# A change to a kernel

A Trainium2 kernel in raw Bass. Each change is traced through the code before it is run; then its result is given, and at the end why.

## The inputs

From the reference program:

~~~python
D_MODEL = 1024
BATCH = 1
SEQ = 512
DEPTH = 1
MLSTM_HEADS = 4
MLSTM_HEAD_DIM = D_MODEL // 8
MLSTM_WIDTH = MLSTM_HEADS * MLSTM_HEAD_DIM
HGRN_HEADS = 4
HGRN_HEAD_DIM = D_MODEL // 8
HGRN_WIDTH = HGRN_HEADS * HGRN_HEAD_DIM
MIX_WIDTH = MLSTM_WIDTH + HGRN_WIDTH
CONV_WIDTH = 4
MLSTM_CHUNK = 64
HGRN_CHUNK = 16
D_FF = ((8 * D_MODEL // 3 + 255) // 256) * 256
FFN_RESIDUAL_WEIGHT = 0.5
EPS = 1e-6
N_MOD = 9
M_NEG = -1e30
PROJ_SPLITS = [MLSTM_WIDTH, MLSTM_WIDTH, MLSTM_WIDTH, MLSTM_WIDTH, 2 * MLSTM_HEADS,
               HGRN_WIDTH, HGRN_WIDTH, HGRN_WIDTH, HGRN_WIDTH]
PROJ_WIDTH = sum(PROJ_SPLITS)
PROJ_IDX = list(np.cumsum(PROJ_SPLITS)[:-1])
DEPTH_2 = 2
GRID_W = 64
N_MIXERS = 2
NA_HEADS = 16
NA_HEAD_DIM = D_MODEL // NA_HEADS
NA_KH = 8
NA_KW = 16
DA_HEADS = 8
DA_HEAD_DIM = D_MODEL // (2 * DA_HEADS)
Q_BLOCK = 128
T5_BUCKETS = 32
T5_MAX_DIST = 128
D_FF_2 = 2816
CONV_WIDTH_2 = 3
PLE_DIM = 256
N_NORMS = 5
N_A_LAYERS = (DEPTH_2 + 1) // 2
def setup_inputs(seed=0):
    out = dict(first_inputs(seed))
    for name, value in second_inputs(seed + 1).items():
        if name != "x":
            out[name + "_2"] = value
    return out
def setup_inputs(seed=0):
    import zlib
    import numpy as np
    out = dict(_drawn_inputs(seed))
    spreads = {}
    factors = {'ffn1_pre_g': 4.535,
     'ffn1_post_g': 5.387,
     'mlstm_conv_b': 37.939,
     'hgrn_norm_g': 13.445,
     'ffn2_pre_g': 4.961,
     'ffn2_post_g': 6.058,
     't5_table_2': 8.0,
     'ffn_conv_b_2': 3.868,
     'mlstm_norm_g': 4.097,
     'da_subln_g_2': 7.377,
     'hgrn_lb_logits': 3.153}
    for name, (base, spread) in spreads.items():
        noise = np.random.default_rng([zlib.crc32(name.encode()), seed]).standard_normal(out[name].shape)
        drawn = base * np.exp(spread * noise) if base else spread * noise
        out[name] = __import__('jax').numpy.asarray(drawn.astype(out[name].dtype))
    for name, factor in factors.items():
        out[name] = (out[name] * factor).astype(out[name].dtype)
    return out
~~~

## The kernel

This version passes the check below. Parts that the changes do not touch are left out, as marked.

~~~python
from contextlib import ExitStack
import numpy as np
import concourse.bass as bass
from concourse import mybir
F32 = mybir.dt.float32
F32R = mybir.dt.float32r
U8 = mybir.dt.uint8
ALU = mybir.AluOpType
ACT = mybir.ActivationFunctionType
P = 128
D = 1024
S = 512
KT = D // P
# ... lines 14 to 58 left out
def build(nc, A, out):
    ctx = ExitStack()
    with ctx:
# ... lines 62 to 195 left out
        ms_ready = sem("ms_ready")
        rstd_ready = sem("rstd_ready")
# ... lines 198 to 220 left out
        mb_mm = sem("mb_mm")
        warg = sem("warg")
        wexp = sem("wexp")
        wdiag = sem("wdiag")
        sc_mm = sem("sc_mm")
        s_ready = sem("s_ready")
        nd_mm = sem("nd_mm")
        mt_mm = sem("mt_mm")
        em_ready = sem("em_ready")
        lv_d = sem("lv_d")
        lv_e = sem("lv_e")
        lv_m = sem("lv_m")
        lv_p = sem("lv_p")
        lv_c = sem("lv_c")
        ho_ready = sem("ho_ready")
        hsq = sem("hsq")
        hmm = sem("hmm")
        hr_ready = sem("hr_ready")
        ho2_ready = sem("ho2_ready")
        o_hi = sem("o_hi")
        o_ready = sem("o_ready")
        mask_sel = sem("mask_sel")
        mask_mm = sem("mask_mm")
        mask_ready = sem("mask_ready")
        rpb_out = sem("rpb_out")
        nhank_in = [sem("nhank_in0"), sem("nhank_in1")]
        rpb_skew_out = sem("rpb_skew_out")
        rows_skew_out = sem("rows_skew_out")
        nbias_ready = sem("nbias_ready")
        av_in = sem("av_in")
        na_s = sem("na_s")
        na_m = sem("na_m")
        na_e = sem("na_e")
        na_p = sem("na_p")
        na_t = sem("na_t")
        na_c = sem("na_c")
        na_o = sem("na_o")
        dbias_in = [sem("dbias_in0"), sem("dbias_in1")]
        qk_hi = sem("qk_hi")
        qk_lo = sem("qk_lo")
        da_s = sem("da_s")
        da_m = sem("da_m")
        da_e = sem("da_e")
        da_p = sem("da_p")
        da_t = sem("da_t")
        da_c = sem("da_c")
        da_o = sem("da_o")
        p_in = sem("p_in")
        ph_ready = sem("ph_ready")
        pl_ready = sem("pl_ready")
        pg_ready = sem("pg_ready")
        proj_mm = sem("proj_mm")
        lev_ready = sem("lev_ready")
        pw_in = sem("pw_in")
        pw_hi = sem("pw_hi")
        pw_lo = sem("pw_lo")
        proj_out = sem("proj_out")
        pproj_in = sem("pproj_in")
        dve_sem = sem("dve_steps")
        act_sem = sem("act_steps")
        out_sem = sem("out_sem")
        W = {n: A[n][0] for n in ("ffn1_w_gate", "ffn1_w_up", "ffn1_w_down", "w_in", "w_out", "ffn2_w_gate",
                                  "ffn2_w_up", "ffn2_w_down", "na_w_qkv_2", "na_w_o_2", "da_w_qkv_2", "da_w_o_2")}
        def cols(w, c0, n=UC):
            return w[:, bass.ds(c0, n)].rearrange("(k p) n -> p k n", p=P)
        PS = G + X
        units = []
        UB = {}
        BB = {}
        TB = {}
        BANK = []
        ORD = []
        def phase(name, n_units, tiles, banks=None):
            UB[name], BB[name], TB[name] = len(units), 2 * len(units), len(BANK)
            units.extend([(name, i) for i in range(n_units)])
            for i in range(tiles):
                b = banks[i % len(banks)] if banks else (BANK[-1] + 1) % 4 if BANK else 0
                ORD.append(BANK.count(b))
                BANK.append(b)
        N_FFN_U = 2 * J + 4 * len(CHUNKS)
# ... lines 301 to 310 stand in the diff
            phase(f"ao{layer}", 4, 8, (0, 1, 4, 5, 2, 3, 0, 1))
            phase(f"ffn{2 + layer}", N_FFN_U, N_FFN_T)
            phase(f"gate{layer}", 4, 8, (0, 1, 2, 3))
        NU = len(units)
        NB = 2 * NU
        GATE = [lambda c: cols(W["ffn1_w_gate"], c), lambda c: cols(W["ffn2_w_gate"], c),
                lambda c: cols(A["ffn_w_in_2"][0], c), lambda c: cols(A["ffn_w_in_2"][1], c)]
        UP = [lambda c: cols(W["ffn1_w_up"], c), lambda c: cols(W["ffn2_w_up"], c),
              lambda c: cols(A["ffn_w_in_2"][0], c + F), lambda c: cols(A["ffn_w_in_2"][1], c + F)]
        DOWN = [W["ffn1_w_down"], W["ffn2_w_down"], A["ffn_w_out_2"][0], A["ffn_w_out_2"][1]]
        MIX = (("hf", 0), ("hq", 0), ("hi", 0), ("q", 0), ("v", 0), ("k", 0), ("if", 0), ("hf", 1), ("hq", 1),
               ("q", 1), ("k", 1), ("hi", 1), ("v", 1), ("hg", 0), ("hg", 1), ("mo", 0), ("mo", 1))
        GATE_UNIT = MIX.index(("if", 0))
        MIX_COL = {"q": 0, "k": 512, "v": 1024, "mo": 1536, "if": 2048, "hq": 2056, "hf": 2568,
                   "hi": 3080, "hg": 3592}
        QKV = [(kind, g) for g in range(4) for kind in range(3)]
        TAP_ORDER = [2 * half + t + (NH if kind == "k" else 0) for kind, half in MIX if kind in "qk" for t in range(2)]
        def mix_tile(i, t):
            return TB["mix"] + 2 * i + t - (1 if i > GATE_UNIT else 0)
        def mix_of(kind, x):
            i = MIX.index((kind, x // 2))
            return mix_tile(i, x % 2)
        HEADS = (("H", 0), ("H", 1), ("M", 0), ("M", 1), ("H", 2), ("H", 3), ("M", 2), ("M", 3))
        SLOTS = []
        FIN = {}
        for z, (kind, x) in enumerate(HEADS):
            for i in range(LEVELS + 1 if kind == "H" else TT + 1):
                SLOTS.append((z, kind, x, i))
            for f, behind in enumerate((0, 1, 2, 3) if z < 7 else (0, 1, 1, 2)):
                FIN.setdefault(len(SLOTS) + behind, []).append((z, kind, x, f))
        SLOTS += 4 * [(8, "", 0, 0)]
        BESIDE = [b for b in range(6, 34) if b != 13]
        BATCHES = (14, 24, 39, 49)
        def mix_steps(s):
            if s > 53:
                return 2 if s < 60 else 4 if s == 60 else 3 if s == 61 else 0
            if s == 53:
                return 1
            return (4 if SLOTS[s][1] == "H" else 3) + (4 if s - 1 in BATCHES else 0)
        MIX_DONE = [sum(mix_steps(u) for u in range(s)) for s in range(len(SLOTS))]
        def blocks_behind(s):
            ended = [b for n, b in enumerate(BESIDE) if s and MIX_DONE[s - 1] < 8 * (n + 1) <= MIX_DONE[s]]
            return [(BB["mix"] + b, *MIX[b // 2], b % 2, mix_tile(b // 2, b % 2)) for b in ended]
        GATE_SLOT = {51: ("H", 0), 52: ("H", 1), 53: ("H", 2), 54: ("H", 3), 55: ("M", 0), 56: ("M", 1),
                     58: ("M", 2), 62: ("M", 3)}
        O_ORDER = list(GATE_SLOT.values())
        def o_tile(kind, x):
            return x if kind == "M" else NH + x
        def silu_hg(x):
            return mqk[:, (0, 1, 4, 5)[x], :]
        def unit_dma(n):
            name, i = units[n]
            slot = raw[:, n % 2, :]
            full = slot.rearrange("p (k n) -> p k n", n=UC)
            if name.startswith("ffn"):
                f = int(name[3:])
                if i < 2 * J:
                    return full, (UP if i % 2 else GATE)[f](i // 2 * UC)
                q, (k0, kn) = (i - 2 * J) // 3, CHUNKS[(i - 2 * J) % 3]
                return full[:, 0:kn, :], cols(DOWN[f][k0 * P:(k0 + kn) * P, :], q * UC)
            if name == "mix":
                kind, half = MIX[i]
                if kind == "if":
                    return full[:, :, 0:4], cols(W["w_in"], MIX_COL[kind], 4)
                return full, cols(W["w_in"], MIX_COL[kind] + half * UC)
            if name == "mixo":
                return full, cols(W["w_out"], i * UC)
            layer = int(name[-1])
            if name.startswith("qkv"):
                return full, cols(W[("na", "da")[layer] + "_w_qkv_2"], QKV[i][0] * D + QKV[i][1] * UC)
            if name.startswith("ao"):
                return full, cols(W[("na", "da")[layer] + "_w_o_2"], i * UC)
            return full, cols(A["ple_w_gate_2"][layer], i * UC)
        def half_parts(hh):
            n, t = divmod(hh, 2)
            name, i = units[n]
            s = hh % 4
            full = raw[:, n % 2, :].rearrange("p (k n) -> p k n", n=UC)
            if name == "mix" and i == GATE_UNIT and t:
                return full[:, 0:1, 0:4], lambda w: w[:, s, 0:1, 0:4]
# ... lines 391 to 437 left out
            return tile[:, n, :], qkh[:, 4 * (r // 2) + 2 * (i % 2) + r % 2, :], lower[:, n, :]
        def da_v(x):
            return x % 4 * P
        def f32(ap):
            return ap.bitcast(F32)
        def flat(ap):
            return ap.rearrange("p a s -> p (a s)")
        PHL = ((hidl[:, 4:6, :], hidl[:, 6:8, :]), (hidh[:, 8:10, :], hidh[:, 10:12, :]))
        PW = ((flat(mqk[:, 4:8, :]), flat(hidh[:, 0:4, :]), flat(hidl[:, 0:4, :])),
              (flat(att[:, :, :]), flat(hidl[:, 10:14, :]), flat(hidl[:, 18:22, :])))
        HALVES = (slice(0, D), slice(D, 2 * D))
        def pp(layer, t):
            return (mo, hg)[t // 4][:, t % 4, :] if layer == 0 else (hf, hv)[t // 4][:, t % 4, :]
        def head_bank(x):
            return X[0] if x < 2 * NH else G[3]
        def head_root(x):
            return R[:, :] if x < 2 * NH else B2[:, 0, 0:S]
        WIN = ((0, 192, 0), (64, 256, 192), (192, 256, 192), (320, 192, 448))
        def na_steps(s):
            return (4, 4, 3) if s < 5 else (4, 3, 3) if s < 11 else (3, 3, 3)
        NA_DONE = [sum(sum(na_steps(u)) for u in range(s)) for s in range(17)]
        NA_BLOCKS = [[x for x in range(6, 24) if NA_DONE[s] < 8 * (x - 5) <= NA_DONE[s + 1]] for s in range(16)]
        def da_steps(t):
            if t < 27:
                return (1, 2) if t % 4 == 1 else (2, 4)
            return ((2, 1), (2, 1), (1, 0), (2, 1), (2, 2), (1, 2), (3, 2))[t - 27]
        DA_DONE = [sum(sum(da_steps(u)) for u in range(t + 1)) for t in range(28)]
        DA_BLOCKS = {t: [x for x in range(6, 24) if 8 * (x - 5) <= DA_DONE[t] and (t == 0 or 8 * (x - 5) > DA_DONE[t - 1])]
                     for t in range(28)}
        def by_column(ap):
            return ap.rearrange("p (r c) -> p c r", c=64)
        def columns_of(ap):
            return ap.rearrange("p (c r) -> p c r", r=8)
        rows_dram = nc.dram_tensor("t5_rows", (8, BIAS_ROW), F32, kind="Internal").ap()
        rows_skew = nc.dram_tensor("t5_skew", (8, P, BIAS_ROW), F32, kind="Internal").ap()
        skew_dram = nc.dram_tensor("rpb_skew", (16 * 16, 8, 15 * 32), F32, kind="Internal").ap()
        rpb_dram = nc.dram_tensor("rpb_rows", (16, 16, 15, 32), F32, kind="Internal").ap()
        proj_dram = nc.dram_tensor("proj_rows", (2, P, KT, S), F32, kind="Internal").ap()
        block = ctx.enter_context(nc.Block())
        @block.sync
        def _(sp):
            ada = A["ada_w"][0].rearrange("(k p) n -> p k n", p=P)
            def load_ahead(i):
                sp.dma_start(ada_place(i).rearrange("p (k n) -> p k n", n=UC), ada[:, :, i * UC:(i + 1) * UC])\
                    .then_inc(ada_in[i], 16)
            def load(n):
                if n >= 2:
                    sp.wait_ge(lo, 2 * (n - 2) + 2)
                if units[n] == ("mix", GATE_UNIT):
                    full = raw[:, n % 2, :].rearrange("p (k n) -> p k n", n=UC)
                    sp.dma_start(full[:, :, 32:36], cols(W["w_in"], MIX_COL["if"] + 4, 4)).then_inc(fcols_in, 16)
                dst, src = unit_dma(n)
                sp.dma_start(dst, src).then_inc(loaded[n % 2], 16)
            def load_p(layer):
                sp.dma_start(p32[:, :, :], A["pT"][layer].rearrange("(k p) t -> p k t", p=P)).then_inc(p_in, 16)
            def load_pw(layer):
                sp.dma_start(PW[layer][0].rearrange("p (k n) -> p k n", n=D), cols(A["ple_w_proj_2"][layer], 0, D))\
                    .then_inc(pw_in, 16)
            def store_proj(layer):
                for t in range(KT):
                    evicted(sp, TB[f"proj{layer}"] + t)
                    sp.dma_start(proj_dram[layer, :, t, :], pp(layer, t)).then_inc(proj_out, 16)
            for i in (0, 4):
                load_ahead(i)
            load(0)
            load(1)
            for i in (1, 5, 2, 6, 3, 7):
                load_ahead(i)
            load(2)
            load_ahead(8)
            load(3)
            for i in (9, 11, 13, 15):
                load_ahead(i)
            sp.wait_ge(row_mm, 2)
            load_ahead(10)
            sp.wait_ge(msum_ready, ADA_FIRST)
            load_ahead(12)
            sp.wait_ge(row_mm, 3)
            load_ahead(14)
            for n in range(4, NU):
# ... lines 518 to 524 stand in the diff
                    sp.wait_ge(done, BB["ffn0"] + GU + 20)
                    load_pw(0)
                if n == UB["ffn1"]:
                    sp.wait_ge(nd_mm, 8)
                    load_pw(1)
                if n == UB["mix"] + 4:
                    store_proj(0)
                if n == UB["ffn1"] + 4:
                    store_proj(1)
                for layer in range(2):
                    if n == UB[f"gate{layer}"] + 1:
                        sp.wait_ge(done, BB[f"ffn{2 + layer}"] + GU + 20)
                        sp.wait_ge(proj_out, 16 * KT * (layer + 1))
                        sp.dma_start(pproj[:, :, :], proj_dram[layer]).then_inc(pproj_in, 16)
                load(n)
            for k in range(KT):
                sp.wait_ge(h_ready, H_END - KT + k + 1)
                sp.dma_start(out.rearrange("(k p) t -> p k t", p=P)[:, k, :], h[:, k, :]).then_inc(out_sem, 16)
            sp.wait_ge(out_sem, 16 * KT)
        @block.gpsimd
        def _(pool):
            nc.gpsimd.memset(ones[:, :], 1.0).then_inc(memset_done, 1)
            nc.gpsimd.memset(lamc[:, 4:5], EPS).then_inc(memset_done, 1)
            nc.gpsimd.memset(lamc[:, 5:6], 0.0).then_inc(memset_done, 1)
            nc.gpsimd.memset(ada_row[:, :], 0.0).then_inc(memset_done, 1)
            def na_v(g):
                if g == 0:
                    pool.wait_ge(mask_mm, 1)
                evicted(pool, TB["qkv0"] + 6 * g + 4)
                evicted(pool, TB["qkv0"] + 6 * g + 5)
                c = slice(g * UC, (g + 1) * UC)
                pool.dma_start(av[0:64, 0, c], staged[0:64, 0, :]).then_inc(av_in, 16)
                pool.dma_start(av[0:64, 1:4, c], staged[64:P, 0:3, :]).then_inc(av_in, 16)
                pool.dma_start(av[64:P, 1:4, c], staged[0:64, 1:4, :]).then_inc(av_in, 16)
                pool.dma_start(av_last[:, c], staged[64:P, 3, :]).then_inc(av_in, 16)
            def na_bands():
                pool.wait_ge(rpb_skew_out, 128)
                pool.wait_ge(done, BB["qkv0"])
                for p in range(8):
                    if p >= 2:
                        pool.wait_ge(nbias_ready, p - 1)
                    for m in range(2):
                        src = bass.AP(skew_dram.tensor, skew_dram.offset + (2 * p + m) * 16 * 8 * 480 + 7 * 32,
                                      [[8 * 480, 16], [480 - 32, 8], [1, UC]])
                        pool.dma_start(nhank[:, p % 2, m, :], src).then_inc(nhank_in[p % 2], 16)
                    if p % 2:
                        na_v(p // 2)
            def da_bands():
                pool.wait_ge(rows_skew_out, 16)
                pool.wait_ge(done, BB["qkv1"])
                for x in range(8):
                    if x >= 2:
                        pool.wait_ge(da_m, 8 * (x - 1))
                    src = bass.AP(rows_skew.tensor, rows_skew.offset + x * P * BIAS_ROW + P - 1,
                                  [[BIAS_ROW - 1, P], [1, NAB]])
                    pool.dma_start(dbias[:, x % 2, :], src).then_inc(dbias_in[x % 2], 16)
            def p_lower(layer):
                pool.wait_ge(ph_ready, layer + 1)
                ph, pl = PHL[layer]
                nc.gpsimd.tensor_tensor(flat(pl), flat(p32[:, :, :]), f32(flat(ph)), ALU.subtract)\
                    .then_inc(pl_ready, 1)
            def pw_lower(layer):
                if layer:
                    pool.wait_ge(mt_mm, NH)
                src, upper, lower = PW[layer]
                for i, c in enumerate(HALVES):
                    pool.wait_ge(pw_hi, 2 * layer + i + 1)
                    nc.gpsimd.tensor_tensor(lower[:, c], src[:, c], f32(upper[:, c]), ALU.subtract).then_inc(pw_lo, 1)
            ada = A["ada_w"][0].rearrange("(k p) n -> p k n", p=P)
            pool.wait_ge(sq_acc, KT)
            pool.wait_ge(y_ready, KT)
            for i in range(16, 36):
                if i > 16:
                    pool.wait_ge(msum_ready, ADA_SEQ.index(i - 1) + 1)
                pool.dma_start(ada_c.rearrange("p (k n) -> p k n", n=UC), ada[:, :, i * UC:(i + 1) * UC])\
                    .then_inc(ada_c_in, 16)
            pool.wait_ge(ada_done, len(ADA_SEQ))
            band = A["rpb_band"]
            for q in range(16):
                pool.dma_start(rpb_dram[:, 15 - q, :, :],
# ... lines 605 to 625 left out
                if e == 7:
                    na_bands()
                if e == 12:
                    da_bands()
        @block.scalar
        def _(act):
            st = Steps(act, act_sem)
            act.dma_start(vec[:, 0:NVEC], A["vecs"]).then_inc(vec_in, 16)
            act.dma_start(small[:, 0:8], A["small"]).then_inc(vec_in, 16)
            for k in range(KT):
                act.dma_start(h[:, k, :], A["xT"][k * P:(k + 1) * P, :]).then_inc(x_in[k], 16)
            act.dma_start(cst[:, :], A["consts"]).then_inc(consts_in, 16)
            act.wait_ge(vec_in, 32)
            nc.scalar.activation(silc[:, 0:KT], vec[:, VOFF["c"]:VOFF["c"] + KT], ACT.Silu).then_inc(setup_act, 1)
            def setup_loads():
                act.wait_ge(done, BB["ffn0"] + GU)
                act.dma_start(levels[:, :, :], A["levels"].rearrange("p (a s) -> p a s", a=2)).then_inc(setup_in, 16)
                act.dma_start(onehot[:, :], A["onehot"]).then_inc(setup_in, 16)
                act.dma_start(t5[:, 0:8], A["t5_table_2"]).then_inc(setup_in, 16)
            def setup():
                act.wait_ge(setup_in, 48)
                nc.scalar.activation(lev[:, :, :].rearrange("p (a l) s -> p a (l s)", a=2), levels[:, :, :], ACT.Copy)\
                    .then_inc(lev_ready, 1)
                act.wait_ge(setup_dve, 1)
                lbv = vec[:, VOFF["lb"]:VOFF["lb"] + 8]
                nc.scalar.activation(lbv, lbv, ACT.Exp).then_inc(setup_act, 1)
                act.wait_ge(setup_pe, 3)
                nc.scalar.activation(lamc[:, 0:2], X[0][:, 0:2], ACT.Exp).then_inc(setup_act, 1)
                for i in range(2):
                    st.step(nc.scalar.activation(t5rows[:, i * S:(i + 1) * S], X[2 + i][0:8, :], ACT.Copy, scale=-1.0))
                st.wait()
                act.dma_start(rows_dram, t5rows[:, :]).then_inc(rows_out, 16)
            def split_hi(hh):
                if hh >= NB:
                    return
                n = hh // 2
                act.wait_ge(loaded[n % 2], 16 * (n // 2 + 1))
                if units[n] == ("mix", GATE_UNIT):
                    act.wait_ge(fcols_in, 16)
                if hh >= 4:
                    act.wait_ge(done, half_free(hh - 4))
                src, place = half_parts(hh)
                nc.scalar.activation(place(wh), src, ACT.Copy).then_inc(hi, 1)
            def p_upper(layer):
                act.wait_ge(p_in, 16 * (layer + 1))
                if layer:
                    act.wait_ge(nd_mm, 2 * NH)
                else:
                    act.wait_ge(done, BB["ffn0"] + GU + 20)
                nc.scalar.activation(flat(PHL[layer][0]), flat(p32[:, :, :]), ACT.Copy).then_inc(ph_ready, 1)
            def pw_upper(layer, i):
                act.wait_ge(pw_in, 16 * (layer + 1))
                src, upper, _ = PW[layer]
                nc.scalar.activation(upper[:, HALVES[i]], src[:, HALVES[i]], ACT.Copy).then_inc(pw_hi, 1)
            def proj_tile(layer, t):
                g = TB[f"proj{layer}"] + t
                act.wait_ge(proj_mm, KT * layer + t + 1)
                nc.scalar.activation(pp(layer, t), PS[BANK[g]][:, :], ACT.Copy).then_inc(gfree[BANK[g]], 1)
            def square(e, k, src):
                n = SQ[e] + k
                if n >= 2:
                    act.wait_ge(sq_acc, n - 1)
                nc.scalar.activation(C2[:, n % 2, :], src, ACT.Square, scale=1.0 / 32.0).then_inc(sq_ready, 1)
            def log_and_exp():
                nc.scalar.preload_act_table_set("natural_log_exp_and_others")
            def rsqrt(to, of, bias, scale=1.0):
                if bias is None:
                    st.do(nc.scalar.activation(to, of, ACT.Ln, scale=scale))
                else:
                    st.do(nc.scalar.activation(to, of, ACT.Ln, bias=bias, scale=scale))
                return nc.scalar.activation(to, to, ACT.Exp, scale=-0.5)
            def root(e):
                to, of = root_place(e), X[0][:, :]
                if e == 11:
                    act.wait_ge(stat_mm, 1)
                elif e in SQ:
                    act.wait_ge(sq_acc, SQ[e] + KT)
                else:
                    act.wait_ge(ms_ready, POST[e])
                    of = ms[:, :]
# ... lines 706 to 718 stand in the diff
                        act.wait_ge(y_ready, n - 1)
# ... lines 720 to 725 stand in the diff
                    .then_inc(yh_ready, 1)
                if e == 11:
                    square(e, k, h[:, k, :])
            def out_tile(e, k, b, g, yo):
                act.wait_ge(done, b + 1)
                square(e, k, PS[BANK[g]][:, :])
                nc.scalar.activation(yo[:, k, :], PS[BANK[g]][:, :], ACT.Identity, scale=post_scale(e)[:, k:k + 1])\
                    .then_inc(gfree[BANK[g]], 1)
                evicted(act, g)
                if 2 <= k < KT - 1:
                    act.wait_ge(sums_acc, (KT - 2) * POST[e] + k - 1)
                if k == KT - 1:
                    act.wait_ge(most_mm, POST[e] + 1)
                to = acc_yy if k == 0 else A2[:, 1, :] if k < KT - 1 else acc[:, :]
                nc.scalar.activation(to, yo[:, k, :], ACT.Square, scale=1.0 / 32.0).then_inc(yy_ready, 1)
            def turn(n):
                x = h[:, n, :] if n < KT else ms[:, :]
                act.wait_ge(y_ready, KT * (PRE[4] + 1))
                act.wait_ge(h_turned, n)
                st.do(nc.scalar.activation(columns_of(C2[:, 0, :]), by_column(x), ACT.Copy))
                nc.scalar.activation(x, C2[:, 0, :], ACT.Copy).then_inc(h_turned, 1)
            def ffn(f, e):
                b0, g0, conv, hb = BB[f"ffn{f}"], TB[f"ffn{f}"], f >= 2, FT * f
                for j in range(J):
                    for i in range(2):
                        b, g = b0 + 4 * j + i, g0 + 4 * j + i
                        split_hi(b + 4)
                        act.wait_ge(done, b + 1)
                        if not conv:
                            if j:
                                act.wait_ge(hid_ready, hb + 2 * j + i - 1)
                            to, of = A2[:, i, :], PS[BANK[g]][:, :]
                            if f == 1:
                                to, of = columns_of(to), by_column(of)
                            nc.scalar.activation(to, of, ACT.Silu).then_inc(gfree[BANK[g]], 1)
                    for i in range(2):
                        b, g = b0 + 4 * j + 2 + i, g0 + 4 * j + 2 + i
                        if conv and j == 0 and i == 0:
                            root(e - 1)
                        split_hi(b + 4)
                        if conv:
                            act.wait_ge(conv_ready, FT * (f - 2) + 2 * j + i + 1)
                            if j:
                                act.wait_ge(hid_ready, hb + 2 * j + i - 1)
                            bias = vec[:, VOFF["fconv_b"] + FT * (f - 2):VOFF["fconv_b"] + FT * (f - 1)]
                            nc.scalar.activation(A2[:, i, :], C2[:, i, :], ACT.Gelu_apprx_tanh,
                                                 bias=bias[:, 2 * j + i:2 * j + i + 1]).then_inc(sg_ready, 1)
                        evicted(act, g)
                        nc.scalar.activation(hidh[:, 2 * j + i, :], A2[:, i, :], ACT.Copy).then_inc(hidh_ready, 1)
                    if f == 1 and 1 <= j < KT + 2:
                        turn(j - 1)
                log_and_exp()
                if f == 0:
                    act.wait_ge(msum_ready, len(ADA_SEQ))
                    act.wait_ge(coef_ready, 5)
                    setup_loads()
                for s in range(12):
                    for t in range(2):
                        b = b0 + GU + 2 * s + t
                        q, ch = divmod(s, 3)
                        last = s == 11 and t == 1
                        if f == 0 and s == 10:
                            if t == 0:
                                p_upper(0)
                            else:
                                pw_upper(0, 0)
                                pw_upper(0, 1)
                        if not last:
                            split_hi(b + 4)
                        if f == 0 and s == 6 and t == 0:
                            setup()
                        if ch == 2:
                            out_tile(e, 2 * q + t, b, g0 + GU + 2 * q + t, yo_ffn)
                root(e)
                split_hi(b0 + GU + 24 + 3)
            def product(name, e, yo):
                for b in range(8):
                    if b < 4:
                        split_hi(BB[name] + b + 4)
                    out_tile(e, b, BB[name] + b, TB[name] + b, yo)
                    if name == "mixo" and b == 3:
# ... lines 807 to 809 left out
                    if name == "mixo" and b in (4, 5):
# ... lines 811 to 1090 left out
            def turn_back(e, t):
                if t > 1:
                    act.wait_ge(h_ready, H_BASE[e] + t - 1)
                else:
                    act.wait_ge(ms_ready, POST[e])
# ... lines 1096 to 1142 left out
            product("mixo", 3, yo_mix)
# ... lines 1144 to 1162 left out
        def _(dve):
# ... lines 1164 to 1227 left out
            def root(e):
                dve.wait_ge(rstd_ready, e + 1)
# ... lines 1230 to 1284 left out
            def join_sums(e):
# ... lines 1286 to 1290 left out
                nc.vector.tensor_tensor(ms[:, :], ms[:, :], x, ALU.add).then_inc(ms_ready, 1)
                dve.wait_ge(ms_ready, POST[e] + 1)
# ... lines 1293 to 1836 left out
            product("mixo", 3, yo_mix)
# ... lines 1838 to 1853 left out
        def _(pe):
# ... lines 1855 to 1905 left out
                    if middle is not None and k == (kn - 2 if at is None else at):
                        middle()
                    ins = passes(PS[BANK[g]][:, :], wh[:, s, k, :], wl[:, s, k, :], xh[:, k0 + k, :], xl[:, k0 + k, :],
                                 k0 + k == 0, k0 + k == k_all - 1)
                ins.then_inc(done, 1)
            def opening(b, g, e, count, xh, xl, before=None):
                rounds = KT if count < 4 else KT - 2
                for k in range(rounds):
                    if before is not None:
                        before(k)
                    pe.wait_ge(yh_ready, KT * PRE[e] + k + 1)
                    for i in range(count):
                        if k == 0:
                            pe.wait_ge(lo, b + i + 1)
                            bank_free(pe, g + i)
                        s = (b + i) % 4
                        nc.tensor.matmul(PS[BANK[g + i]][:, :], wh[:, s, k, :], xh[:, k, :], start=k == 0, stop=False)
                        nc.tensor.matmul(PS[BANK[g + i]][:, :], wl[:, s, k, :], xh[:, k, :], start=False, stop=False)
                    pe.wait_ge(y_ready, KT * PRE[e] + k + 1)
                    for i in range(count):
                        ins = nc.tensor.matmul(PS[BANK[g + i]][:, :], wh[:, (b + i) % 4, k, :], xl[:, k, :],
                                               start=False, stop=k == KT - 1)
                        if k == KT - 1:
                            ins.then_inc(done, 1)
                if count == 4:
                    pe.wait_ge(y_ready, KT * PRE[e] + KT)
                    for i in range(count):
                        s = (b + i) % 4
                        for k in (KT - 2, KT - 1):
                            ins = passes(PS[BANK[g + i]][:, :], wh[:, s, k, :], wl[:, s, k, :], xh[:, k, :],
                                         xl[:, k, :], False, k == KT - 1)
                        ins.then_inc(done, 1)
            def token_major(b, g, t, xh, xl):
                for _ in token_major_steps(b, g, t, xh, xl):
                    pass
            def token_major_steps(b, g, t, xh, xl):
                n = b // 2
                s = 2 * (n % 2)
                pe.wait_ge(lo, 2 * n + 2)
                bank_free(pe, g)
                for a in range(2):
                    j = 2 * t + a
                    bank = PS[BANK[g]][:, a * UC:(a + 1) * UC].rearrange("p (a c) -> p a c", a=2)
                    for k in range(KT):
                        ins = passes(bank, wh[:, s:s + 2, k, :], wl[:, s:s + 2, k, :], xh[:, k, j * P:(j + 1) * P],
                                     xl[:, k, j * P:(j + 1) * P], k == 0, k == KT - 1, swap=True)
                        if k % 2 and not (a and k == KT - 1):
                            yield
                ins.then_inc(done, 1)
                yield
            def stat_most(e):
                n = SQ[e] + KT - 1
                pe.wait_ge(sq_acc, n)
                nc.tensor.matmul(X[0][:, :], ones[:, :], acc[:, :],
                                 start=True, stop=False).then_inc(most_mm, 1)
            def stat_last(e):
                n, p = SQ[e] + KT - 1, POST[e]
                pe.wait_ge(sq_ready, n + 1)
                c = C2[:, n % 2, :]
                nc.tensor.matmul(X[0][:, :], ones[:, :], c, start=False, stop=True)\
                    .then_inc(sq_acc, 1)
                pe.wait_ge(sums_acc, (KT - 2) * (p + 1))
                nc.tensor.matmul(X[2][:, :], ones[:, :], acc_hy, start=True, stop=False)
                nc.tensor.matmul(X[3][:, :], ones[:, :], acc_yy, start=True, stop=False)
                pe.wait_ge(hy_last, p + 1)
                nc.tensor.matmul(X[2][:, :], ones[:, :], C2[:, 0, :], start=False, stop=True)
                pe.wait_ge(yy_ready, KT * (p + 1))
                nc.tensor.matmul(X[3][:, :], ones[:, :], acc[:, :], start=False, stop=True).then_inc(sums_mm, 1)
            def stat_each(e):
                for k in range(KT):
                    n = SQ[e] + k
                    pe.wait_ge(sq_ready, n + 1)
                    nc.tensor.matmul(X[0][:, :], ones[:, :], C2[:, n % 2, :], start=k == 0, stop=k == KT - 1)\
                        .then_inc(sq_acc, 1)
            def stat_late(e):
                pe.wait_ge(sq_acc, SQ[e] + KT)
                nc.tensor.matmul(X[0][:, :], ones[:, :], acc[:, :], start=True, stop=True).then_inc(stat_mm, 1)
            def proj(layer):
                g0, (_, upper, lower), (ph, pl) = TB[f"proj{layer}"], PW[layer], PHL[layer]
                pe.wait_ge(pl_ready, layer + 1)
# ... lines 1986 to 1991 stand in the diff
                                     k == 0, k == 1)
                    ins.then_inc(proj_mm, 1)
            def ffn(f, e):
                b0, g0 = BB[f"ffn{f}"], TB[f"ffn{f}"]
                seq = ADA_FIRST
                first = 3 if e in DEFER else 4
                opening(b0, g0, e, first, yh, yl, ada_pair if f == 0 else None)
                for x in range(first, GU):
                    if f == 0 and x >= 5 and (x < 21 or x >= 22 and x % 2 == 0 or x == GU - 1):
                        modulate(seq)
                        seq += 1
                    gemm(b0 + x, g0 + x, yh, yl)
                    if f == 0 and x == 4:
                        pe.wait_ge(coef_ready, 4)
                for s in range(12):
                    q, (k0, kn) = s // 3, CHUNKS[s % 3]
                    for t in range(2):
                        if q == 0 and t == 0:
                            pe.wait_ge(hid_ready, FT * f + k0 + kn)
                        if f == 0 and s == 5 and t == 0:
                            setup()
                        gemm(b0 + GU + 2 * s + t, g0 + GU + 2 * q + t, hidh, hidl, k0, kn, FT)
                stat_most(e + 1)
                stat_last(e + 1)
            def product(name, e, o_count, xh, xl, first=0):
                pe.wait_ge(o_ready, o_count)
                for b in range(first, 8):
                    gemm(BB[name] + b, TB[name] + b, xh, xl)
                stat_most(e)
                stat_last(e)
            def head_stat(x, den=None):
                pe.wait_ge(hsq, x + 1)
                ins = nc.tensor.matmul(head_bank(x)[:, :], ones[:, :], C2[:, 0, :] if x >= 2 * NH else acc[:, :],
                                       start=True, stop=den is None)
                if den is not None:
                    pe.wait_ge(dsq_ready, den + 1)
                    ins = nc.tensor.matmul(head_bank(x)[:, :], ones[:, :], R[:, :], start=False, stop=True)
                ins.then_inc(hmm, 1)
            def output_steps(name, o_base, k_of, xh, xl, x_read):
                b, g = BB[name], TB[name]
                for tiles, order in (((0, 1), range(6)), ((2, 3), range(6)), (range(4), (6,)), (range(4), (7,))):
                    for n in order:
                        pe.wait_ge(o_ready, o_base + n + 1)
                        for i in tiles:
                            s, k = (b + i) % 4, k_of(n)
                            if n == 0:
                                pe.wait_ge(lo, b + i + 1)
                                bank_free(pe, g + i)
                                if i == 2:
                                    x_read()
                            ins = passes(PS[BANK[g + i]][:, :], wh[:, s, k, :], wl[:, s, k, :], xh[:, k, :], xl[:, k, :],
                                         n == 0, n == KT - 1)
                            if n == KT - 1:
                                ins.then_inc(done, 1)
                            yield
            def beside_mixers():
                b0 = BB["mix"]
                for x in BESIDE:
                    b, kind, g = b0 + x, MIX[x // 2][0], mix_tile(x // 2, x % 2)
                    if kind in ("v", "hi"):
                        yield from token_major_steps(b, g, x % 2, yh, yl)
                        continue
                    pe.wait_ge(lo, b + (2 if kind == "if" else 1))
                    bank_free(pe, g)
                    for k in range(KT):
                        ins = passes(PS[BANK[g]][:, :], wh[:, b % 4, k, :], wl[:, b % 4, k, :], yh[:, k, :],
                                     yl[:, k, :], k == 0, k == KT - 1)
                        if k == KT - 1:
                            ins.then_inc(done, 2 if kind == "if" else 1)
                        yield
                yield from output_steps("mixo", 0, lambda n: o_tile(*O_ORDER[n]), moh, mol,
                                        lambda: pe.wait_ge(s_ready, TT * NH))
            def mix():
                b0, g0 = BB["mix"], TB["mix"]
                opening(b0, g0, 2, 3, yh, yl)
                gemm(b0 + 3, g0 + 3, yh, yl)
                for t in range(2):
                    token_major(b0 + 4 + t, g0 + 4 + t, t, yh, yl)
                side = beside_mixers()
                def more(n):
# ... lines 2072 to 2191 left out
            def qkv_first(layer, e):
# ... lines 2193 to 2195 left out
                pe.wait_ge(rstd_ready, e + 1)
# ... lines 2197 to 2372 left out
            product("mixo", 3, 8, moh, mol, 4)
# ... lines 2374 to 2453 left out
~~~

## The check

Each version is built for the chip and then run in the instruction-level simulator with its race detector on. The run must end, and the outputs must be finite and agree with the reference within bounds. A version can fail by a data race, a semaphore race, a deadlock, NaN or inf, wrong values, a read of memory that it has not written, or a refusal by the build. The simulator fills memory that was never written with NaN and refuses most reads of bytes that still belong to an earlier tile.

## Change 1, to the kernel above

~~~diff
--- before.py
+++ after.py
@@ -301,10 +301,10 @@
         N_FFN_T = 4 * J + 8
         GU = 4 * J
         phase("ffn0", N_FFN_U, N_FFN_T)
-        phase("proj0", 0, 8, (0, 1, 2, 3))
+        phase("proj0", 0, 8, (0, 1, 2, 3, 5, 4, 6, 7))
         phase("mix", 17, 33, (0, 1, 2, 3) + 14 * (0, 1) + (0,))
         phase("mixo", 4, 8, (1, 0, 6, 7, 2, 3, 1, 0))
-        phase("proj1", 0, 8, (2, 3, 1, 0))
+        phase("proj1", 0, 8, (2, 3, 1, 0, 5, 4, 6, 7))
         phase("ffn1", N_FFN_U, N_FFN_T)
         for layer in range(2):
             phase(f"qkv{layer}", 12, 24, (0, 1, 2, 3) + 10 * (0, 1))
@@ -518,7 +518,7 @@
                 if n == UB["ffn0"] + 2 * J + 10:
                     sp.wait_ge(lev_ready, 1)
                     load_p(0)
-                if n == UB["mixo"] + 2:
+                if n == UB["mixo"]:
                     sp.wait_ge(done, BB["mixo"])
                     load_p(1)
                 if n == UB["mix"] + 1:
@@ -706,13 +706,11 @@
                 rsqrt(to, of, lamc[:, 5:6] if e in LATE else lamc[:, 4:5]).then_inc(rstd_ready, 1)
             def pre_bias(e, first=None):
                 if e:
-                    for t in range(2):
-                        proj_tile(e // 2 - 1, t)
+                    proj_tile(e // 2 - 1, 0)
                     root(e)
+                    proj_tile(e // 2 - 1, 1)
                 scale, bias = pre_scale(e)
                 for k in range(KT) if first is None else first:
-                    if e and 1 <= k < 7:
-                        proj_tile(e // 2 - 1, k + 1)
                     n = KT * PRE[e] + k
                     act.wait_ge(t_ready, KT * (e // 2) + k + 1)
                     if k >= 2:
@@ -720,6 +718,8 @@
                     st.do(nc.scalar.activation(B2[:, k % 2, 0:S], A2[:, k % 2, :], ACT.Identity,
                                                scale=scale[:, k:k + 1], bias=bias[:, k:k + 1]))
                     nc.scalar.activation(yh[:, k, :], B2[:, k % 2, 0:S], ACT.Copy).then_inc(yh_ready, 1)
+                    if e and k < KT - 2:
+                        proj_tile(e // 2 - 1, k + 2)
             def y_of_h(e, k, hb, dst):
                 act.wait_ge(h_ready, hb + k + 1)
                 nc.scalar.activation(dst[:, k, :], h[:, k, :], ACT.Identity, scale=pre_scale(e)[0][:, k:k + 1])\
@@ -1986,6 +1986,10 @@
                 pe.wait_ge(pw_lo, 2 * (layer + 1))
                 for t in range(KT):
                     bank_free(pe, g0 + t)
+                    if t == 5:
+                        pe.wait_ge(rstd_ready, 2 * layer + 2)
+                    if t == 6:
+                        pe.wait_ge(ms_ready, layer + 1)
                     for k in range(2):
                         c = slice(k * D + t * P, k * D + (t + 1) * P)
                         ins = passes(PS[BANK[g0 + t]][:, :], upper[:, c], lower[:, c], ph[:, k, :], pl[:, k, :],
~~~

### Trace

1. The hunks, in order.
 - `phase("proj0", ...)` and `phase("proj1", ...)`: tiles t=4..7 go to banks 5, 4, 6, 7, which are X[1], X[0], X[2], X[3] through `PS = G + X`. ORD and later default banks change with them.
 - Sync queue: `load_p(1)` and `wait_ge(done, BB["mixo"])` go from before `load(UB["mixo"] + 2)` to before `load(UB["mixo"])`.
 - `pre_bias`: the order of `proj_tile` calls against `root(e)` and the `yh` steps.
 - PE `proj`: waits on `rstd_ready` before t=5 and on `ms_ready` before t=6.

2. Bank numbering. Before, proj1 ended on bank 0, so ffn1 started on 1. Now it ends on 7 and (7+1)%4 = 0, so ffn1 starts on 0. mix, mixo and qkv name their banks. ORD is formed by `BANK.count(b)`: mixo tile 2 on bank 6 had ORD 0 and now has 1, matched by the increment in `proj_tile(0, 6)` on `gfree[BANK[g]]`. mixo already used 6 and 7 and ao uses 4 and 5, so those `gfree` entries exist. The renumbering follows the table.

3. Does PE overwrite X[0] before the root reads it? For layer 0, t=5 waits for `rstd_ready` 2. `root(e)` with e=1 reads X[0] and its last operation makes the second increment. For layer 1 the value is 4, which is root(3). X[2] and X[3] hold the sums of `stat_last`. `join_sums` increments `ms_ready` on its last addition and then waits for `POST[e] + 1`, so the values 1 and 2 match layer + 1. Its operand reads are partly left out. X[1] is not written by `stat_most` or `stat_last`; its previous readers are left out.

4. Can the added PE waits block? At layer 0, root(1) stands at the end of the ACT `ffn`, before `pre_bias(2)`, and depends on `sq_acc`, incremented by `stat_last`, ahead of `proj` on PE. The join likewise needs `sums_mm` from there. No cycle with tiles 5 to 7.

5. Order in `pre_bias` against the openings. ACT now runs tile 0, root, tile 1, yh0, tile 2, yh1, tile 3, ..., yh5, tile 7, yh6, yh7. The mix opening takes `yh_ready` for k=0 and then banks 0, 1, 2, which are tiles 0, 1, 2. Tile 2 is evicted just after yh0 and needs no opening matmul. For ffn1 the first bank is 0, which is proj1's tile 3, evicted after yh1; k=1 there waits only for `t_ready`. That closes too. Later users of X are behind PE's wait for the eighth yh, which ACT produces after tile 7, or for the eighth y, which VectorE makes from that yh, and the Trainium skill's PSUM page calls the ScalarE queue strict FIFO.

6. The moved load. At n=UB["mixo"] the sync queue now does `sp.wait_ge(done, BB["mixo"])` before `load(n)`. The mix phase has 17 units, 34 blocks (0..33), so this value needs block 33 finished. Until then unit mixo0, halves 34 and 35 counted from the mix base, is not loaded. Before the change, mixo0 and mixo1 were loaded without that wait.

7. Does anything needed for block 33 wait for mixo0? `split_hi(hh)` waits for `loaded[n % 2]` at `16 * (n // 2 + 1)`, which blocks the ACT queue in order. The visible pattern is four ahead: `split_hi(b + 4)` in `ffn`. In `product`, `if b < 4: split_hi(BB[name] + b + 4)` makes only mixo halves 4..7. Halves 0..3 must therefore be split earlier, inside the mix code. The place rule `s = hh % 4` with `half_free(hh - 4)` makes half 34 splittable once block 30 is done, 35 after 31, and so on: `blocks_behind` for blocks 30..33 gives exactly 34..37. The ACT mix lines are left out, but this is the schedule that the printed parts leave room for.

8. Slot numbers. S=512 gives 9 levels, and the H heads have 10 slots; the M heads have TT+1 = 5. That is 60 slots plus 4, which fits GATE_SLOT's 62. Steps for slots 0..52: H 40*4 = 160, M 13*3 = 39, batches (slots 15, 25, 40, 50) 16, total 215. Slot 53 adds 1: 216 = 27*8, the 27 entries of BESIDE. So block 33 finishes in slot 53. Block 30 is entry n=23 and ends at 192 steps. MIX_DONE[47] = 190 and MIX_DONE[48] = 194, so it ends in slot 47 and `blocks_behind(48)` hands it over.

9. Following ACT from slot 48: it reaches the split of half 34 and waits for mixo0. Sync waits for block 33. PE has blocks 31, 32, 33 to run, spread over slots 47 to 53. MIX banks alternate 0 and 1 in this range, so block 33 needs block 31's tile evicted. Blocks 30..33 are the "mo" gates. In addition, PE's slots 48..53 interleave mixer work needing exponentials and copies from ACT. A stalled ACT stops both.

10. Could the splits be late enough to escape? PE's `output_steps` waits `lo` for halves 34 and 35 at slot 54, the step after block 33's end. An ACT that split all four only after block 33 would avoid the cycle, but would stall the output at once. The four-ahead scheme, also implied by the raw ring of two units, argues against it.

11. p32 itself: its guard value is unchanged, so the earlier position makes no new overwrite; it only holds back the weight load.

12. Weighing. The bank moves and the two PE waits close on the printed lines, apart from X[1]'s earlier readers and the join's hidden reads. The moved sync wait makes a circle: ACT waits for mixo0's load, the load for block 33, block 33 for ACT. It does not depend on timing, since the queues are in order. The remaining doubt is the hidden place of splits 34..37. A deadlock is forecast.

Verdict before the run: it deadlocks (chance of passing: 21 in 100).

### Result

The version deadlocked.

~~~text
DeadlockException: Deadlock detected!
simulate(): machine quiescent with 22 timeline(s) still parked — deadlock:
  core 0 I-12556: parked on SemWait { wait: SyncWait { sync_type: semaphore, id: 105, ant_name: Some("gfree0"), wait_mode: sem_ge_imm, wait_value: Some(29), wait_reg: None }, receive_overhead_ns: 29 }
  core 0 I-1705: parked on SemWait { wait: SyncWait { sync_type: semaphore, id: 101, ant_name: Some("loaded1"), wait_mode: sem_ge_imm, wait_value: Some(416), wait_reg: None }, receive_overhead_ns: 4 }
  core 0 I-193: parked on SemWait { wait: SyncWait { sync_type: semaphore, id: 104, ant_name: Some("done"), wait_mode: sem_ge_imm, wait_value: Some(102), wait_reg: None }, receive_overhead_ns: 0 }
  core 0 I-5908: parked on SemWait { wait: SyncWait { sync_type: semaphore, id: 102, ant_name: Some("hi"), wait_mode: sem_ge_imm, wait_value: Some(103), wait_reg: None }, receive_overhead_ns: 7 }
  core 0 I-625: parked on SemWait { wait: SyncWait { sync_type: semaphore, id: 191, ant_name: Some("wexp"), wait_mode: sem_ge_imm, wait_value: Some(9), wait_reg: None }, receive_overhead_ns: 35 }
[cut]
~~~

## Trying a fix

Steps 6, 7 and 9 found this. `done` 102 is `BB["mixo"]` on sync; `loaded1` 416 is unit 51, mixo0, awaited for half 102; `hi` 103 is that split. `gfree0` 29 is block 33's bank. `load_p(1)` must follow both first mixo loads, since a guard before mixo1 likely closes the circle too.

~~~diff
--- before.py
+++ after.py
@@ -519,5 +519,5 @@
                     sp.wait_ge(lev_ready, 1)
                     load_p(0)
-                if n == UB["mixo"]:
+                if n == UB["mixo"] + 2:
                     sp.wait_ge(done, BB["mixo"])
                     load_p(1)
~~~

Units mixo0 and mixo1 load before sync waits for `done` 102, so ACT can split the halves that it needs while block 33 is pending. The guard on `p32` keeps its value. The bank moves, PE waits and new eviction order stay and close on printed lines. The run had not reached `proj1`, so a slip there, or a left-out reader of an X bank, could still show. Passing is more likely than not. Chance of passing: 77 in 100.

The patched version passed the check.

The pass confirms that the move of `load_p(1)` was the fault and that no further one stops this run. The patch cures the circle and gives up that one hunk whole, the earlier load of `p32`; bank moves, PE waits and eviction order stay, but no run tested any of them alone. That a guard before mixo1 would also hang is a guess at left-out lines. The patched version was not run on a chip.

## Why change 1 failed

The deciding rule is in the code: the in-order sync queue must not hold a load behind a wait whose producer needs that load. Before the change, units 51 and 52 were issued ahead of the wait. A chip would be expected to hang too: the waits are in the program, and the Trainium skill's page on debugging hangs names unsatisfiable semaphore waits as a cause.

The trace in hindsight. The forecast was right. Steps 6 to 9 decided it, and the recount of step 8 agrees: 190 and 194 steps lie around entry 23's 192, and 216 = 27 * 8 at the end.

Step 7 rested on left-out ACT lines, steps 8 and 9 on a level count and mixer work not printed, and step 10 on the four-ahead scheme. The message settles that ACT asked for the first mixo half before the last mix block was done. Why `gfree0` stays below 29 while ACT is parked lies in left-out lines; the pass without the moved wait bears that link out.

The X[1] and join doubts of steps 3 and 12 are eased by the patched version, which keeps the bank moves and PE waits and passes.

To carry over. When a guarded load moves earlier on an in-order issuing queue, list the loads now behind its wait. Check whether another engine waits for any of them ahead of work that the wait's producer needs.
